# A change to a kernel

A Trainium2 kernel in raw Bass. Each change is traced through the code before it is run; then its result is given, and at the end why.

## The inputs

From the reference program:

~~~python
D_MODEL = 1024
BATCH = 1
SEQ = 512
DEPTH = 1
PLE_DIM = 256
SGU_WIDTH = D_MODEL
SGU_CHUNK = 128
SGU_GROUPS = 8
SGU_GROUP_WIDTH = SGU_WIDTH // SGU_GROUPS
V_DIM = 128
MLA_HEADS = D_MODEL // V_DIM
QK_NOPE = 128
QK_ROPE = 64
QK_DIM = QK_NOPE + QK_ROPE
Q_LORA = 384
KV_LORA = 256
ROPE_THETA = 10000.0
Q_BLOCK = 128
N_EXPERTS = 64
N_GROUPS = 8
EXPERTS_PER_GROUP = N_EXPERTS // N_GROUPS
TOPK_GROUPS = 4
TOP_K = 8
EXPERT_FF = 256
SHARED_FF = 256
ROUTED_SCALE = 2.5
NORM_EPS = 1e-6
LN_EPS = 1e-5
NEG_INF = -1e30
kernel_name = 'hybrid_sgu_mla_moe_block'
_drawn_inputs = setup_inputs
def setup_inputs(seed: int = 0) -> dict:
    key = jax.random.key(seed)
    ks = iter(jax.random.split(key, 48))
    f32 = jnp.float32
    L = DEPTH
    def nrm(shape, fan_in):
        return jax.random.normal(next(ks), shape, f32) * (fan_in ** -0.5)
    def gain(shape):
        return 1.0 + 0.05 * jax.random.normal(next(ks), shape, f32)
    def small(shape, s):
        return s * jax.random.normal(next(ks), shape, f32)
    in_width = sum(_in_sizes())
    x = jax.random.normal(next(ks), (BATCH, SEQ, D_MODEL), f32)
    p = jax.random.normal(next(ks), (L, BATCH, SEQ, PLE_DIM), f32)
    offsets = jax.random.randint(next(ks), (BATCH, 1), 0, 4096, dtype=jnp.int32)
    positions = offsets + jnp.arange(SEQ, dtype=jnp.int32)[None, :]
    return {
        'x': x,
        'p': p,
        'positions': positions,
        'g_mix': gain((L, D_MODEL)),
        'w_in': nrm((L, D_MODEL, in_width), D_MODEL),
        'sgu_ln_g': gain((L, SGU_WIDTH)),
        'sgu_ln_b': small((L, SGU_WIDTH), 0.02),
        'sgu_w': nrm((L, SGU_GROUPS, SGU_CHUNK, SGU_CHUNK), SGU_CHUNK),
        'sgu_b': small((L, SGU_GROUPS, SGU_CHUNK), 0.02),
        'mla_g_qa': gain((L, Q_LORA)),
        'mla_w_qb': nrm((L, Q_LORA, MLA_HEADS * QK_DIM), Q_LORA),
        'mla_g_kva': gain((L, KV_LORA)),
        'mla_w_kvb': nrm((L, KV_LORA, MLA_HEADS * (QK_NOPE + V_DIM)), KV_LORA),
        'qk_g_q_nope': gain((L, QK_NOPE)),
        'qk_g_k_nope': gain((L, QK_NOPE)),
        'qk_g_q_rope': gain((L, QK_ROPE)),
        'qk_g_k_rope': gain((L, QK_ROPE)),
        'w_o': nrm((L, D_MODEL, D_MODEL), D_MODEL),
        'g_ffn': gain((L, D_MODEL)),
        'w_router': nrm((L, D_MODEL, N_EXPERTS), D_MODEL),
        'b_router': small((L, N_EXPERTS), 0.01),
        'w_exp_gate': nrm((L, N_EXPERTS, D_MODEL, EXPERT_FF), D_MODEL),
        'w_exp_up': nrm((L, N_EXPERTS, D_MODEL, EXPERT_FF), D_MODEL),
        'w_exp_down': nrm((L, N_EXPERTS, EXPERT_FF, D_MODEL), EXPERT_FF),
        'w_sh_gate': nrm((L, D_MODEL, SHARED_FF), D_MODEL),
        'w_sh_up': nrm((L, D_MODEL, SHARED_FF), D_MODEL),
        'w_sh_down': nrm((L, SHARED_FF, D_MODEL), SHARED_FF),
        'g_ple_in': gain((L, D_MODEL)),
        'w_ple_gate': nrm((L, D_MODEL, D_MODEL), D_MODEL),
        'w_ple_proj': nrm((L, PLE_DIM, D_MODEL), PLE_DIM),
        'g_ple_out': gain((L, D_MODEL)),
    }
def setup_inputs(seed=0):
    import zlib
    import numpy as np
    out = dict(_drawn_inputs(seed))
    spreads = {}
    factors = {'qk_g_q_rope': 2.764, 'g_ple_in': 8.0, 'g_ple_out': 2.88}
    for name, (base, spread) in spreads.items():
        noise = np.random.default_rng([zlib.crc32(name.encode()), seed]).standard_normal(out[name].shape)
        drawn = base * np.exp(spread * noise) if base else spread * noise
        out[name] = jnp.asarray(drawn.astype(out[name].dtype))
    for name, factor in factors.items():
        out[name] = (out[name] * factor).astype(out[name].dtype)
    return out
~~~

## The kernel

This version passes the check below. Parts that the changes do not touch are left out, as marked.

~~~python
import concourse.bass as bass
from concourse import mybir
from contextlib import ExitStack
import numpy as np
def hybrid_block_kernel(nc, a, out):
    F32, F32R, BF16 = mybir.dt.float32, mybir.dt.float32r, mybir.dt.bfloat16
    I32, U32 = mybir.dt.int32, mybir.dt.uint32
    ALU, ACT, AX = mybir.AluOpType, mybir.ActivationFunctionType, mybir.AxisListType
    P = 128
    SEQ, D = a["x"].shape[1], a["x"].shape[2]
    NT, KD = SEQ // P, D // P
    PLE = a["p"].shape[3]
    G = a["sgu_w"].shape[1]
    QL, KVL = a["mla_w_qb"].shape[1], a["mla_w_kvb"].shape[1]
    NOPE, ROPE = a["qk_g_q_nope"].shape[1], a["qk_g_q_rope"].shape[1]
    H = a["mla_w_qb"].shape[2] // (NOPE + ROPE)
    QK, VD, HR = NOPE + ROPE, P, ROPE // 2
    E = a["w_router"].shape[2]
    FF = a["w_exp_gate"].shape[3]
# ... lines 20 to 22 left out
    EPS, LN_EPS, THETA = 1e-6, 1e-5, 10000.0
    BIG = 1e30
    LAT = QL + KVL + ROPE
    KQ, KKV, KF = QL // P, KVL // P, FF // P
    OFF_U, OFF_V, OFF_LAT, OFF_GA, OFF_GB = 0, D, 2 * D, 2 * D + LAT, 3 * D + LAT
    NA = H * NT
    RING = 4
    WGU, WDN = KD * 2 * FF, KF * D
    WEXP = WGU + WDN
# ... lines 32 to 34 left out
    h2_dram = nc.dram_tensor("h2_rows", (SEQ, D), F32, kind="Internal").ap()
    pn_dram = nc.dram_tensor("ple_rows", (SEQ, D), F32, kind="Internal").ap()
    y_dram = nc.dram_tensor("expert_rows", (SEQ * TOPK, D), F32, kind="Internal").ap()
    ctx = ExitStack()
    with ctx:
        def sb(name, width, dt=F32):
            return ctx.enter_context(nc.sbuf_tensor(name, [P, width], dt))
        def sb2(name, width):
            with nc.sbuf_tensor(name + "_r", [P, width], F32R) as alias:
                pass
            t = sb(name, width)
            return t, alias
        def sem(name):
            return ctx.enter_context(nc.semaphore(name))
        def v2(t, at, x, y):
            return t[:, at:at + x * y].rearrange("p (x y) -> p x y", x=x)
# ... lines 51 to 55 left out
        hT = v2(hT_, 0, KD, SEQ)
        V = v3(hT_, 0, NT, H, VD)
        hT_hi = v2(hT_r_, 0, KD, SEQ)
        win, win_r = sb2("win", 2 * 4096)
        ya_ = sb("ya", NT * D)
        ya = v2(ya_, 0, NT, D)
        xg = [ya_[:, i * D:(i + 1) * D] for i in range(2)]
        yo = [ya_[:, (2 + i) * D:(3 + i) * D] for i in range(2)]
        arena, arena_r = sb2("arena", RING * WEXP)
        base = 0
        def take(n):
            nonlocal base
            base += n
            return base - n
        o_qT = take(H * SEQ)
        o_kT = take(H * SEQ)
# ... lines 72 to 88 stand in the diff
        wsp = v2(arena, o_qrT, G, P)
        wspT = v2(arena, o_qrT + G * P, G, P)
        latT = v2(arena, o_latT, KQ + KKV, SEQ)
        lat = v2(arena, o_qc, NT, LAT)
        qc = [v3(arena, o_qc + i * NT * 2 * QK, NT, 2, QK) for i in range(2)]
# ... lines 94 to 113 stand in the diff
        xgT = v2(work, D, KD, P)
        sg = work[:, 2 * D:2 * D + FF]
# ... lines 116 to 122 stand in the diff
        ang = [v2(work, D + i * P, NT, HR) for i in range(6)]
        h3 = [work[:, i * D:(i + 1) * D] for i in range(2)]
        gt = work[:, 2 * D:3 * D]
        ident, tri, ones = sb("ident", P), sb("tri", P), sb("ones", P)
        identb, negmask = sb("identb", P, BF16), sb("negmask", P, BF16)
# ... lines 128 to 134 left out
        sm = sb("small", 208)
# ... lines 136 to 154 left out
        st = [sm[:, 44 + 4 * i:48 + 4 * i] for i in range(8)]
        ssl, msl = sm[:, 76:88], sm[:, 88:100]
# ... lines 157 to 164 left out
        rt_sc = v2(work, D, NT, E)
# ... lines 166 to 174 left out
        MT = work[0:E, 0:SEQ]
        cmp_ = work[:, 964:964 + NPASS_MAX]
        addt = sm[:, 176:180]
        pcol = sm[:, 192:193]
        bank = [ctx.enter_context(nc.psum_tensor(f"bank{i}", [P, 512], F32)) for i in range(8)]
# ... lines 180 to 185 stand in the diff
        rms_sq, rms_ms, rms_rt, rms_x = sem("rms_sq"), sem("rms_ms"), sem("rms_rt"), sem("rms_x")
        tr_done, tr_free = sem("tr_done"), [sem(f"tr_free{i}") for i in range(2)]
        pj_done, pj_free = sem("pj_done"), [sem(f"pj_free{i}") for i in range(4)]
        lat_sq, lat_ms, lat_rt, lat_n = sem("lat_sq"), sem("lat_ms"), sem("lat_rt"), sem("lat_n")
        ang_r, sincos, tables, kp_rot = sem("ang_r"), sem("sincos"), sem("tables"), sem("kp_rot")
        rows_ready, cols_done, cols_ready = sem("rows_ready"), sem("cols_done"), sem("cols_ready")
        hi_ready, lo_ready, whi_used, hT_hi_ready = sem("hi_ready"), sem("lo_ready"), sem("whi_used"), sem("hT_hi_ready")
        ga_sig = sem("gate_a_sigmoid")
        wsp_m = sem("wsp_masked")
        ln_ms, ln_rt, ln_x, ln_v = sem("ln_ms"), sem("ln_rt"), sem("ln_x"), sem("ln_v")
        qk_ms, qk_rt, qk_n, q_rot = sem("qk_ms"), sem("qk_rt"), sem("qk_n"), sem("q_rot")
        s_done, nm_ready, exp_done = sem("s_done"), sem("nm_ready"), sem("exp_done")
        pt_done, pt_ready, pv_done = sem("pt_done"), sem("pt_ready"), sem("pv_done")
        o_ready, ya_add = sem("o_ready"), sem("ya_add")
        ple_ms, ple_rt, ple_n = sem("ple_ms"), sem("ple_rt"), sem("ple_n")
        h2_n, h2_st, pn_st = sem("h2_n"), sem("h2_stored"), sem("pn_stored")
        rt_logit, rt_score, m_ready = sem("rt_logit"), sem("rt_score"), sem("m_ready")
        rk_done, ks_done, rank_ready, R_ready, nb_ready = sem("rk_done"), sem("ks_done"), sem("rank_ready"), sem("R_ready"), sem("nb_ready")
        sh_gu, sh_silu, sh_a, sh_at, sh_aT, sh_dn, sh_y = (sem(f"sh_{n}") for n in ("gu", "silu", "a", "at", "aT", "dn", "y"))
        held = sem("held")
        xg_zero = sem("xg_zero")
        w_gu = [sem(f"w_gu{r}") for r in range(RING)]
        w_dn = [sem(f"w_dn{r}") for r in range(RING)]
        sel_ready, tab_done, tab_sum, idx_ready = sem("sel_ready"), sem("tab_done"), sem("tab_sum"), sem("idx_ready")
        gath = [sem(f"gathered{i}") for i in range(2)]
        scat = [sem(f"scattered{i}") for i in range(2)]
        xt_done, xta, xtb = sem("xt_done"), sem("xt_evac_a"), sem("xt_evac_b")
        gu_done, silu_done, a_ready, at_done, at_ready = sem("gu_done"), sem("silu_done"), sem("a_ready"), sem("at_done"), sem("at_ready")
        dn_done, yA, yB = sem("dn_done"), sem("y_evac_a"), sem("y_evac_b")
        yt_ld = [sem(f"yt_loaded{t}") for t in range(NT)]
        pn_ld, yt_add, yt_red = sem("pn_loaded"), sem("yt_add"), sem("yt_red")
        f_sq, f_ms, f_rt, f_h3 = sem("f_sq"), sem("f_ms"), sem("f_rt"), sem("f_h3")
        g_done, g_sig, g_x, out_st = sem("g_done"), sem("g_sig"), sem("g_x"), sem("out_stored")
# ... lines 219 to 231 stand in the diff
            return (w % 2) * 4096
        def last_P(w):
            if w < W_Q:
                return 4 * (w + 1)
            if w < W_KV:
# ... lines 237 to 245 stand in the diff
            val = b * int(E * per_expert) + c if b is not None else c
            return val if q is None else q * int(RING * per_expert) + val
        w_in = a["w_in"][0]
        def bc(row, n):
            return row.rearrange("(o n) -> o n", o=1).broadcast_to([P, n])
        block = ctx.enter_context(nc.Block())
        @block.sync
        def _(sp):
# ... lines 254 to 260 stand in the diff
            def chunk(w, dst, src):
                if w >= 2:
                    free(w - 2)
                sp.dma_start(dst, src).then_inc(win_ready[w % 2], 16)
# ... lines 265 to 282 left out
            def expert(e, r, one=True):
                for g, name in enumerate(("w_exp_gate", "w_exp_up")):
                    src = a[name][0][e] if one else a[name][0][bass.ds(e, 1)].rearrange("o d f -> (o d) f")
                    sp.dma_start(arena[:, r * WEXP + g * KD * FF:r * WEXP + (g + 1) * KD * FF],
                                 src.rearrange("(p k) f -> p (k f)", p=P)).then_inc(w_gu[r], 16)
                src = a["w_exp_down"][0][e] if one else a["w_exp_down"][0][bass.ds(e, 1)].rearrange("o d f -> (o d) f")
                sp.dma_start(arena[:, r * WEXP + WGU:(r + 1) * WEXP],
# ... lines 290 to 302 stand in the diff
                sp.dma_start(win[:, at0:at0 + KD * FF],
# ... lines 304 to 314 stand in the diff
            with sp.Fori(1, E // RING) as q:
                for r in range(RING):
                    sp.wait_ge(dn_done, q * RING + (r - RING + 1))
                    expert(q * RING + r, r, one=False)
            sp.wait_ge(nb_ready, 1)
            n_pass = sp.value_load(nb_i, min_val=1, max_val=NPASS_MAX)
            with sp.If(n_pass > 1):
                with sp.Fori(1, n_pass) as b:
                    with sp.Fori(0, E // RING) as q:
                        for r in range(RING):
                            sp.wait_ge(dn_done, b * E + q * RING + (r - RING + 1))
# ... lines 326 to 340 left out
        def _(pool):
            steps = [0]
            def link(ins):
                steps[0] += 1
                ins.then_inc(pool_step, 1)
                pool.wait_ge(pool_step, steps[0])
# ... lines 347 to 402 left out
            for c in range(4):
# ... lines 404 to 406 left out
                else:
                    pool.wait_ge(tr_done, step_T(c - 1))
                z = qc[c % 2]
                rotate(z[:, :, :, NOPE:NOPE + HR], z[:, :, :, NOPE + HR:QK], tabq,
                       qrot[:, :, :, 0:HR], qrot[:, :, :, HR:ROPE], False).then_inc(q_rot, 1)
            for i in range(4):
                pool.wait_ge(pj_free[i], P_Q // 4)
            for n in range(NA):
                h, i = divmod(n, NT)
# ... lines 416 to 421 stand in the diff
            pool.wait_ge(nb_ready, 1)
            n_pass = pool.value_load(nb_i, min_val=1, max_val=NPASS_MAX)
            pool.wait_ge(xg_zero, 1)
            last_token, last_row = pool.to_reg(SEQ - 1), pool.to_reg(SEQ * TOPK - 1)
# ... lines 426 to 460 left out
        def _(act):
# ... lines 462 to 502 left out
            def evac(w, t):
                act.wait_ge(pj_done, 4 * w + t + 1)
                b_ = bank[t]
                half = slice((w % 2) * 512, (w % 2 + 1) * 512)
                if w == 0:
                    act.activation(lat[:, t, 0:QL], b_[:, 0:QL], ACT.Copy)
                    act.activation(trash(t * QL, QL), b_[:, 0:QL], ACT.Square,
                                   accum_out=ssl[:, t:t + 1]).then_inc(pj_free[t], 1)
                elif w == 1:
                    act.activation(lat[:, t, QL:LAT], b_[:, 0:KVL + ROPE], ACT.Copy)
                    act.activation(trash(NT * QL + t * KVL, KVL), b_[:, 0:KVL], ACT.Square,
                                   accum_out=ssl[:, NT + t:NT + t + 1])
                    act.activation(trash(NT * (QL + KVL) + t * ROPE, ROPE), b_[:, KVL:KVL + ROPE], ACT.Square,
                                   accum_out=ssl[:, 2 * NT + t:2 * NT + t + 1]).then_inc(pj_free[t], 1)
# ... lines 517 to 538 left out
            for i in range(2):
                T = T_WSP + i
# ... lines 541 to 543 left out
            for k in range(KQ + KKV + 1):
                T = T_LAT + k
# ... lines 546 to 551 left out
            for s in range(9):
                if s < 8:
                    for t in range(NT):
# ... lines 555 to 563 left out
                        b_ = bank[n % 4]
# ... lines 565 to 574 left out
                if 1 <= s <= 4:
                    c = s - 1
                    for h in range(2):
                        T = T_Q + 3 * c + h
# ... lines 579 to 584 left out
            for s in range(NA + 1):
                if s < NA:
# ... lines 587 to 591 left out
                    act.activation(probs[s % 2][:, 0:W], bank[s % 2][:, 0:W], ACT.Exp, bias=nm[:, s % 4:s % 4 + 1],
                                   accum_out=rs[:, s % 4:s % 4 + 1]).then_inc(exp_done, 1)
                if s >= 1:
                    n = s - 1
                    W = (n % NT + 1) * P
                    act.wait_ge(pt_done, n + 1)
# ... lines 598 to 646 stand in the diff
                        act.wait_ge(sh_dn, m - 2)
                    act.activation(aT[(m - 1) % 2], bank[4][:, 0:FF].rearrange("p (k q) -> p k q", k=KF),
                                   ACT.Copy).then_inc(sh_aT, 1)
            act.wait_ge(pn_st, 16 * NT)
            act.wait_ge(nb_ready, 1)
            n_pass = act.value_load(nb_i, min_val=1, max_val=NPASS_MAX)
            def step(b, q, j):
                free = q is None
                if not free or 0 <= j < E:
# ... lines 656 to 658 left out
                    act.activation(sg, bank[2 + j % 2][:, 0:FF], ACT.Silu).then_inc(silu_done, 1)
# ... lines 660 to 704 left out
        def _(dve):
            steps = [0]
            def link(ins):
                steps[0] += 1
                ins.then_inc(dve_step, 1)
                dve.wait_ge(dve_step, steps[0])
            def mean(dst, src, n, eps):
                return dve.tensor_scalar(dst, src, 1.0 / n, eps, ALU.mult, ALU.add)
            def rep(z, shape, axis):
                return z.unsqueeze(axis).broadcast_to(shape)
            def half_T(T):
                return bank[4 + T % 2][:, :].rearrange("p (k q) -> p k q", k=4)
# ... lines 717 to 720 left out
            dve.tensor_copy(sm[:, 0:NROW], bank[7][:, 0:NROW]).then_inc(cols_ready, 1)
            dve.wait_ge(cols_ready, 1)
            def h_evac(t):
# ... lines 724 to 731 stand in the diff
                    dve.wait_ge(hi_ready, KD * w + k + 1)
                    dve.scalar_tensor_tensor(v2(win_r, win_at(w), KD, n)[:, k, :], v2(win, win_at(w), KD, n)[:, k, :],
                                             gmix[:, k:k + 1], whi_r[:, k, 0:n].bitcast(F32), ALU.mult, ALU.subtract).then_inc(lo_ready, 1)
            for t in range(NT):
                dve.wait_ge(rms_sq, t + 1)
                mean(st[1][:, t:t + 1], st[0][:, t:t + 1], D, EPS).then_inc(rms_ms, 1)
                dve.wait_ge(rms_rt, t + 1)
                link(dve.reciprocal(st[3][:, t:t + 1], st[2][:, t:t + 1]))
                dve.tensor_scalar(hst[t], x[:, t, :], st[3][:, t:t + 1], None, ALU.mult).then_inc(rms_x, 1)
# ... lines 741 to 767 left out
            for i, (o, n) in enumerate(((0, QL), (QL, KVL), (QL + KVL, ROPE))):
                dst = lat[:, :, o:o + n]
# ... lines 770 to 785 left out
            for w in (6, 7):
                for t in range(NT):
# ... lines 788 to 790 left out
                    dst = ya[:, t, (w % 2) * 512:(w % 2 + 1) * 512]
                    dve.tensor_tensor(dst, dst, bank[t][:, :], ALU.mult).then_inc(pj_free[t], 1)
            split(9)
            for g in range(G):
                n = P_SGU + g
                dve.wait_ge(pj_done, n + 1)
                dst = ya[:, :, g * P:(g + 1) * P]
                dve.scalar_tensor_tensor(dst, bank[n % 4][:, :].rearrange("p (t c) -> p t c", t=NT),
                                         bsp[:, g:g + 1], dst, ALU.add, ALU.mult).then_inc(pj_free[n % 4], 1)
            for s in range(9):
# ... lines 801 to 809 left out
                if 1 <= s <= 4:
                    T = T_Q + 3 * (s - 1) + 2
                    dve.wait_ge(tr_done, T + 1)
                    dve.tensor_copy(qrT[:, s - 1, :], bank[4 + T % 2][:, :]).then_inc(tr_free[T % 2], 1)
                elif s >= 5:
                    for h in range(2):
                        T = T_K + 2 * (s - 5) + h
                        dve.wait_ge(tr_done, T + 1)
                        dve.tensor_copy(kT[:, 2 * (s - 5) + h, :], bank[4 + T % 2][:, :]).then_inc(tr_free[T % 2], 1)
                if s < 8:
# ... lines 820 to 825 left out
                    dve.tensor_tensor(z[:, :, 0:NOPE], z[:, :, 0:NOPE], rep(msq[:, 0:8], [P, 8, NOPE], 2),
                                      ALU.mult).then_inc(qk_n, 1)
            for s in range(NA + 2):
# ... lines 829 to 833 left out
                if s >= 2:
                    n = s - 2
                    h, i = divmod(n, NT)
                    dve.wait_ge(pv_done, n + 1)
                    link(dve.reciprocal(rinv[:, n % 4:n % 4 + 1], rs[:, n % 4:n % 4 + 1]))
                    if n >= 2:
# ... lines 840 to 877 stand in the diff
            link(last)
            dve.wait_ge(const_pool, 3)
            dve.wait_ge(rt_score, 1)
            link(dve.tensor_tensor(rt_sel, rt_sc, rep(brt[:, :], [P, NT, E], 1), ALU.add))
# ... lines 882 to 891 left out
            link(dve.tensor_reduce(gr, rt_gt, AX.X, ALU.add))
            link(dve.tensor_scalar(gm, gr, float(TOPG), None, ALU.is_lt))
            link(dve.tensor_scalar(gm, gm, BIG, -BIG, ALU.mult, ALU.add))
            sel4 = rt_sel.rearrange("p t (g e) -> p t g e", g=NG)
            link(dve.tensor_tensor(sel4, sel4, rep(gm, [P, NT, NG, EG], 3), ALU.add))
# ... lines 897 to 902 stand in the diff
            link(last)
            dve.tensor_tensor(rt_M, rt_rep, rt_sel, ALU.not_equal).then_inc(m_ready, 1)
            dve.wait_ge(m_ready, 1)
            link(dve.tensor_tensor(rt_sc, rt_sc, rt_M, ALU.mult))
            link(dve.tensor_reduce(rden, rt_sc, AX.X, ALU.add))
            link(dve.reciprocal(rden, rden))
            link(dve.tensor_scalar(rden, rden, ROUTED, None, ALU.mult))
            link(dve.tensor_tensor(rt_sc, rt_sc, rep(rden, [P, NT, E], 2), ALU.mult))
            for i in range(3):
                part = Rv[:, :, :, 6 + i].rearrange("p e t -> p t e")
# ... lines 913 to 918 stand in the diff
            dve.tensor_copy(Rv[:, :, :, 1], tile_)
# ... lines 920 to 945 stand in the diff
                dve.tensor_copy(MT[:, i * 256:(i + 1) * 256], bank[4 + T % 2][0:E, 0:256]).then_inc(tr_free[T % 2], 1)
            sh_hidden(2)
            dve.wait_ge(rk_done, 1)
# ... lines 949 to 951 left out
            dve.tensor_scalar(rank_[:, :], rank_[:, :], -1.0, None, ALU.add).then_inc(rank_ready, 1)
# ... lines 953 to 957 left out
            dve.tensor_scalar(nb_i, cmp_[0:1, 0:1], 1.0, None, ALU.add).then_inc(nb_ready, 1)
# ... lines 959 to 1022 left out
            for t in range(NT):
# ... lines 1024 to 1034 left out
                for half in range(2):
                    T = T_H3 + 2 * t + half
# ... lines 1037 to 1043 left out
        def _(pe):
            def transposes(T, srcs, rows=P):
                if T >= 2:
                    pe.wait_ge(tr_free[T % 2], T // 2)
                for i, src in enumerate(srcs):
                    last = pe.transpose(bank[4 + T % 2][0:rows, i * P:(i + 1) * P], src, ident[:, :])
                last.then_inc(tr_done, 1)
            def project(n, pairs, width):
                if n >= 4:
                    pe.wait_ge(pj_free[n % 4], n // 4)
                for i, (l, r) in enumerate(pairs):
                    last = pe.matmul(bank[n % 4][:, 0:width], l, r, start=(i == 0), stop=(i == len(pairs) - 1))
                return last
            def blocks(z, half):
                return [z[:, k * P:(k + 1) * P] for k in range(4 * half, 4 * half + 4)]
            def tok(t):
                return slice(t * P, (t + 1) * P)
# ... lines 1061 to 1067 left out
            def z_chunk(slot, width, free, before):
                lo = v2(win_r, win_at(slot), KD, width)
                for t in range(NT):
                    if free is None:
                        for i in range(2):
                            pe.wait_ge(tr_free[i], t + 1)
                    else:
                        pe.wait_ge(pj_free[t], free)
# ... lines 1076 to 1082 stand in the diff
                        last = pe.matmul(b_, x_lo, w_hi, start=False, stop=False)
                        if t == NT - 1:
                            last.then_inc(whi_used, 1)
                        last = pe.matmul(b_, x_hi, w_lo, start=False, stop=(k == KD - 1))
                    last.then_inc(pj_done, 1)
# ... lines 1088 to 1108 left out
            for s in range(9):
                if s < 8:
                    w = W_Q + s
                    pe.wait_ge(win_ready[w % 2], win_count(w))
                    nk, k0, width = (KQ, 0, 2 * QK) if s < 4 else (KKV, KQ, 512)
# ... lines 1114 to 1131 left out
            for s in range(NA + 2):
                if s < NA:
# ... lines 1134 to 1137 left out
                    b_ = bank[s % 2]
# ... lines 1139 to 1150 left out
                if s >= 2:
# ... lines 1152 to 1156 left out
                    for k in range(i + 1):
                        last = pe.matmul(bank[2 + n % 2][:, 0:VD], probsT[n % 2][:, tok(k)], V[:, k, h, :],
                                         start=(k == 0), stop=(k == i))
                    last.then_inc(pv_done, 1)
# ... lines 1161 to 1200 stand in the diff
            shgu = win[:, win_at(1):win_at(1) + WGU].rearrange("p (g k f) -> p k g f", g=2, k=KD)
            shdn = v2(win, win_at(0), KF, D)
            def gate_up(bk, xT, w):
                for k in range(KD):
# ... lines 1205 to 1216 left out
            for m in range(NT + 2):
# ... lines 1218 to 1221 left out
                if m == 2:
                    pe.wait_ge(m_ready, 1)
                    pe.wait_ge(sh_aT, 1)
                    for i in range(2):
                        T = T_MT + i
# ... lines 1227 to 1351 left out
~~~

## The check

Each version is built for the chip and then run in the instruction-level simulator with its race detector on. The run must end, and the outputs must be finite and agree with the reference within bounds. A version can fail by a data race, a semaphore race, a deadlock, NaN or inf, wrong values, a read of memory that it has not written, or a refusal by the build. The simulator fills memory that was never written with NaN and refuses most reads of bytes that still belong to an earlier tile.

## Change 1, to the kernel above

~~~diff
--- before.py
+++ after.py
@@ -72,17 +72,19 @@
         o_sigb = take(NT * D)
         o_qrT = take(H // 2 * SEQ)
         o_qc = take(2 * NT * 2 * QK)
+        o_kpeT = take(SEQ)
+        o_otmp = take(512)
+        o_tab = take(2 * 4 * NT * HR)
         o_sq = take(NT * 2 * QK)
-        o_spare = take(512)
-        o_tab = take(2 * 4 * NT * HR)
-        o_kpeT = take(SEQ)
+        take(512)
         o_latT = take((KQ + KKV) * SEQ)
         assert base <= RING * WEXP
         qT, kT = v2(arena, o_qT, H, SEQ), v2(arena, o_kT, H, SEQ)
         vbuf = v2(arena, o_qT, NT, D)
         whi_r = v2(arena_r, o_kT, KD, 512)
-        hT_lo = v2(arena_r, o_kpeT, KD, SEQ)
-        assert o_kpeT + KD * SEQ <= RING * WEXP
+        hT_lo = [(4, 6, v2(arena_r, o_kpeT, 2, SEQ)), (0, 4, v2(arena_r, o_latT, 4, SEQ)),
+                 (6, 8, v2(arena_r, o_latT + 4 * SEQ, 2, SEQ))]
+        assert o_latT + 6 * SEQ <= RING * WEXP
         sigb = v2(arena, o_sigb, NT, D)
         hst = [arena[:, o_sigb + i * D:o_sigb + (i + 1) * D] for i in range(4)]
         qrT = v2(arena, o_qrT, H // 2, SEQ)
@@ -94,20 +96,26 @@
         sqc = v3(arena, o_sq, NT, 2, QK)
         probs = [arena[:, o_qc + i * SEQ:o_qc + (i + 1) * SEQ] for i in range(2)]
         probsT = [arena[:, o_qc + (2 + i) * SEQ:o_qc + (3 + i) * SEQ] for i in range(2)]
-        otmp = [arena[:, o_sq + i * P:o_sq + (i + 1) * P] for i in range(2)]
+        otmp = [arena[:, o_otmp + i * P:o_otmp + (i + 1) * P] for i in range(2)]
         lng, lnb = arena[:, o_sq:o_sq + D], arena[:, o_sq + D:o_sq + 2 * D]
         kpeT = arena[:, o_kpeT:o_kpeT + SEQ]
         tabq = [v2(arena, o_tab + i * NT * HR, NT, HR) for i in range(4)]
         tabk = [v2(arena, o_tab + (4 + i) * NT * HR, NT, HR) for i in range(4)]
-        z3 = 3 * WEXP
-        gffn, gpo = arena[:, z3:z3 + D], arena[:, z3 + D:z3 + 2 * D]
-        h2s = [arena[:, z3 + (2 + i) * D:z3 + (3 + i) * D] for i in range(4)]
+        wpj = v2(arena, 0, PLE // P, D)
+        pT = v2(arena, PLE // P * D, PLE // P, SEQ)
+        o_psq = PLE // P * (D + SEQ)
+        mT = [[v2(arena_r, WEXP + (2 * part + i) * D, KD, P) for i in range(2)] for part in range(2)]
+        z2 = 2 * WEXP
+        gffn, gpo = arena[:, z2:z2 + D], arena[:, z2 + D:z2 + 2 * D]
+        h2s = [arena[:, z2 + (2 + i) * D:z2 + (3 + i) * D] for i in range(4)]
         wgu = [arena[:, r * WEXP:r * WEXP + WGU].rearrange("p (g k f) -> p k g f", g=2, k=KD)
                for r in range(RING)]
         wdn = [v2(arena, r * WEXP + WGU, KF, D) for r in range(RING)]
         YT = TOPK * D
         yt = [arena[:, (t % 3) * YT:(t % 3 + 1) * YT] for t in range(NT)]
-        work = sb("work", 3328)
+        work, work_r = sb2("work", 3328)
+        wo_at = [(arena_r, 3 * WEXP + i * 512) for i in range(WEXP // 512)] + [(work_r, D + i * 512) for i in range(4)]
+        wo_hi = [[t_[:, o:o + 512] for t_, o in wo_at[c * KD:(c + 1) * KD]] for c in range(2)]
         S_all = work[:, 0:SEQ].bitcast(BF16)
         S_ = [S_all[:, i * SEQ:(i + 1) * SEQ].rearrange("p (t q) -> p t q", t=NT)
               for i in range(2)]
@@ -116,7 +124,6 @@
         a_ = [v2(work, 2 * D + FF * (1 + i), KF, P) for i in range(2)]
         aT = [v2(work, 2 * D + FF * (3 + i), KF, P) for i in range(2)]
         pbuf = v2(work, 0, NT, PLE)
-        pT = v2(work, D, PLE // P, SEQ)
         rt = [v3(work, 2 * D + i * 256, NT, 2, HR) for i in range(2)]
         qrot = v3(work, 0, NT, 2, ROPE)
         kprot = v3(work, 512, NT, 2, ROPE)
@@ -180,6 +187,7 @@
         ld_x = [sem(f"x_loaded{t}") for t in range(NT)]
         ld_small, ld_pos, ld_wsp, ld_ln = sem("small_loaded"), sem("pos_loaded"), sem("wsp_loaded"), sem("ln_loaded")
         ld_late = sem("late_loaded")
+        ld_p, ld_pj, wo_hi_r, wo_lo_r, mT_hi = sem("p_loaded"), sem("proj_loaded"), sem("wo_hi_ready"), sem("wo_lo_ready"), sem("mT_hi_ready")
         win_ready = [sem(f"win_ready{i}") for i in range(2)]
         const_pool = sem("const_pool")
         dve_step, pool_step = sem("dve_step"), sem("pool_step")
@@ -219,13 +227,13 @@
         T_H, T_WSP, T_LAT, T_KPE, T_Q = 0, 2 * NT, 2 * NT + 2, 2 * NT + 2 + KQ + KKV, 2 * NT + 3 + KQ + KKV
         T_K = T_Q + 3 * (H // 2)
         T_M = T_K + H
-        T_P = T_M + 2 * NT
-        T_H2 = T_P + PLE // P
-        T_MT = T_H2 + 2 * NT
+        T_H2 = T_M + 2 * NT
+        T_P = T_H2 + 2 * (NT - 1)
+        T_MT = T_P + PLE // P + 2
         T_H3 = T_MT + 2
         assert T_H3 % 2 == 0 and T_H2 % 2 == 0
         P_SGU, P_Q, P_KV, P_WO, P_PLE = 40, 48, 64, 80, 88
-        W_Q, W_KV, W_WO, W_PROJ, W_SHGU, W_SHDN, W_GATE = 10, 14, 18, 20, 21, 22, 23
+        W_Q, W_KV, W_WO, W_SHDN, W_SHGU, W_GATE = 10, 14, 18, 20, 21, 22
         def chunk_width(w):
             return (QL, KVL + ROPE)[w] if w < 2 else 512
         def win_at(w):
@@ -237,9 +245,11 @@
                 return P_Q + 4 * (w - W_Q + 1)
             if w < W_WO:
                 return P_KV + 4 * (w - W_KV + 1)
-            return P_WO + 4 * (w - W_WO + 1) if w < W_PROJ else P_PLE + 2 * NT
+            return P_PLE
         def win_count(w):
             return 16 * (w // 2 + 1) + (16 if w % 2 and w >= W_SHGU else 0)
+        def T_h2(t):
+            return T_H2 + 2 * t if t < NT - 1 else T_P + PLE // P
         def step_T(s):
             return T_Q + 3 * (s + 1) if s < 4 else T_K + 2 * (s - 3)
         def at(b, q, per_expert, c):
@@ -254,7 +264,7 @@
             for t in range(NT):
                 sp.dma_start(x[:, t, :], a["x"][0, t * P:(t + 1) * P, :]).then_inc(ld_x[t], 16)
             def free(w):
-                if w < W_SHGU:
+                if w < W_SHDN:
                     sp.wait_ge(pj_done, last_P(w))
                 else:
                     sp.wait_ge(sh_gu if w == W_SHGU else sh_dn, NT)
@@ -290,13 +300,10 @@
                              src.rearrange("(p k) f -> p (k f)", p=P)).then_inc(w_dn[r], 16)
             sp.wait_ge(ya_add, NA)
             sp.wait_ge(kp_rot, 1)
-            sp.dma_start(pbuf, a["p"][0, 0].rearrange("(t q) n -> q t n", q=P)).then_inc(ld_late, 16)
             sp.dma_start(gffn, bc(a["g_ffn"][0], D)).then_inc(ld_late, 16)
             sp.dma_start(gpo, bc(a["g_ple_out"][0], D)).then_inc(ld_late, 16)
-            expert(0, 0)
-            chunk(W_PROJ, v2(win, win_at(W_PROJ), PLE // P, D),
-                  a["w_ple_proj"][0].rearrange("(k p) n -> p k n", p=P))
-            expert(1, 1)
+            sp.dma_start(pbuf, a["p"][0, 0].rearrange("(t q) n -> q t n", q=P)).then_inc(ld_p, 16)
+            sp.dma_start(wpj, a["w_ple_proj"][0].rearrange("(k p) n -> p k n", p=P)).then_inc(ld_pj, 16)
             free(W_SHGU - 2)
             for g, name in enumerate(("w_sh_gate", "w_sh_up")):
                 at0 = win_at(W_SHGU) + g * KD * FF
@@ -304,11 +311,15 @@
                              a[name][0].rearrange("(p k) f -> p (k f)", p=P)).then_inc(win_ready[1], 16)
             chunk(W_SHDN, win[:, win_at(W_SHDN):win_at(W_SHDN) + WDN],
                   a["w_sh_down"][0].rearrange("(p k) f -> p (k f)", p=P))
-            expert(2, 2)
+            expert(1, 1)
+            for i in range(4):
+                sp.wait_ge(pj_free[i], P_PLE // 4 + 2)
+            expert(0, 0)
+            expert(3, 3)
             sp.wait_ge(h2_st, 16 * NT)
             sp.wait_ge(tr_done, T_MT)
             sp.wait_ge(ple_n, NT)
-            expert(3, 3)
+            expert(2, 2)
             for c in range(2):
                 chunk(W_GATE + c, v2(win, win_at(W_GATE + c), KD, 512),
                       a["w_ple_gate"][0][:, c * 512:(c + 1) * 512].rearrange("(k p) n -> p k n", p=P))
@@ -416,6 +427,21 @@
                 pool.wait_ge(o_ready, n + 1)
                 dst = ya[:, i, h * VD:(h + 1) * VD]
                 pool.tensor_tensor(dst, dst, otmp[n % 2], ALU.add).then_inc(ya_add, 1)
+                (c, k), low_part = divmod(n // 2, KD), n % 2
+                if n == 0:
+                    pool.wait_ge(tr_done, T_K)
+                if k == 0 and not low_part:
+                    pool.wait_ge(win_ready[c], win_count(W_WO + c))
+                w_ = v2(win, win_at(c), KD, 512)[:, k, :]
+                if not low_part:
+                    pool.tensor_copy(wo_hi[c][k], w_).then_inc(wo_hi_r, 1)
+                else:
+                    pool.wait_ge(wo_hi_r, n // 2 + 1)
+                    pool.tensor_tensor(v2(win_r, win_at(c), KD, 512)[:, k, :], w_, wo_hi[c][k].bitcast(F32),
+                                       ALU.subtract).then_inc(wo_lo_r, 1)
+            for t in range(NT):
+                pool.wait_ge(ple_n, t + 1)
+                pool.dma_start(pn_dram[t * P:(t + 1) * P, :], ya[:, t, :]).then_inc(pn_st, 16)
             pool.wait_ge(pn_st, 16 * NT)
             pool.memset(ya_[:, 0:2 * D], 0.0).then_inc(xg_zero, 1)
             pool.wait_ge(h2_st, 16 * NT)
@@ -598,49 +624,60 @@
                     if n >= 2:
                         act.wait_ge(pv_done, n - 1)
                     act.activation(probsT[n % 2][:, 0:W], bank[4 + n % 2][:, 0:W], ACT.Copy).then_inc(pt_ready, 1)
-            for T in range(T_M, T_M + 2 * NT, 2):
-                t = (T - T_M) // 2
-                act.wait_ge(tr_done, T + 1)
+            def mT_evac(t):
+                for half in range(2):
+                    T = T_M + 2 * t + half
+                    act.wait_ge(tr_done, T + 1)
+                    act.activation(mT[0][t % 2][:, 4 * half:4 * half + 4, :],
+                                   bank[4 + T % 2][:, :].rearrange("p (k q) -> p k q", k=4), ACT.Copy).then_inc(mT_hi, 1)
+            def x_rms(t):
+                for half in range(2):
+                    n = P_WO + 2 * t + half
+                    act.wait_ge(pj_free[n % 4], n // 4 + 1)
+                act.activation(h2s[t], x[:, t, :], ACT.Square, accum_out=st[0][:, t:t + 1]).then_inc(rms_sq, 1)
+                act.wait_ge(rms_ms, NT + t + 1)
+                act.activation(st[2][:, t:t + 1], st[1][:, t:t + 1], ACT.Sqrt).then_inc(rms_rt, 1)
+            def h2T_evac(t):
+                act.wait_ge(tr_done, T_h2(t) + 1)
+                act.dma_start(h2_dram[t * P:(t + 1) * P, :], h2s[t]).then_inc(h2_st, 16)
                 act.activation(hT[:, 0:4, t * P:(t + 1) * P], bank[4][:, :].rearrange("p (k q) -> p k q", k=4),
                                ACT.Copy).then_inc(tr_free[0], 1)
+            def ple_evac(n):
+                t, half = divmod(n, 2)
+                act.wait_ge(pj_done, P_PLE + n + 1)
+                b_ = bank[(P_PLE + n) % 4]
+                act.activation(ya[:, t, half * 512:(half + 1) * 512], b_[:, :], ACT.Copy)
+                act.activation(arena[:, o_psq + (n % 4) * 512:o_psq + (n % 4 + 1) * 512], b_[:, :], ACT.Square, accum_out=ssl[:, n:n + 1]).then_inc(pj_free[(P_PLE + n) % 4], 1)
+            mT_evac(0)
+            mT_evac(1)
+            for t in range(NT):
+                if t + 2 < NT:
+                    mT_evac(t + 2)
+                x_rms(t)
+                if t >= 1:
+                    h2T_evac(t - 1)
             for k in range(PLE // P):
                 T = T_P + k
                 act.wait_ge(tr_done, T + 1)
                 act.activation(pT[:, k, :], bank[4 + T % 2][:, :], ACT.Copy).then_inc(tr_free[T % 2], 1)
-            for t in range(NT):
-                act.wait_ge(pj_free[t], P_PLE // 4)
-                act.activation(h2s[t], x[:, t, :], ACT.Square, accum_out=st[0][:, t:t + 1]).then_inc(rms_sq, 1)
-            act.wait_ge(rms_ms, NT + 1)
-            act.activation(st[2], st[1], ACT.Sqrt).then_inc(rms_rt, 1)
-            for n in range(2 * NT):
-                t, half = divmod(n, 2)
-                act.wait_ge(pj_done, P_PLE + n + 1)
-                if n == 0:
-                    act.wait_ge(tr_done, T_P)
-                b_ = bank[(P_PLE + n) % 4]
-                act.activation(ya[:, t, half * 512:(half + 1) * 512], b_[:, :], ACT.Copy)
-                act.activation(work[:, (0, 512, 2 * D, 2 * D + 512)[n % 4]:][:, 0:512], b_[:, :], ACT.Square, accum_out=ssl[:, n:n + 1]).then_inc(pj_free[(P_PLE + n) % 4], 1)
-            act.wait_ge(ple_ms, 1)
-            act.activation(st[6], st[5], ACT.Sqrt).then_inc(ple_rt, 1)
-            for t in range(NT):
-                act.wait_ge(h2_n, t + 1)
-                act.dma_start(h2_dram[t * P:(t + 1) * P, :], h2s[t]).then_inc(h2_st, 16)
-            for T in range(T_H2, T_H2 + 2 * NT, 2):
-                t = (T - T_H2) // 2
-                act.wait_ge(tr_done, T + 1)
-                act.activation(hT[:, 0:4, t * P:(t + 1) * P], bank[4][:, :].rearrange("p (k q) -> p k q", k=4),
-                               ACT.Copy).then_inc(tr_free[0], 1)
+            for n in range(4):
+                ple_evac(n)
+            h2T_evac(NT - 1)
+            for n in range(4, 6):
+                ple_evac(n)
             act.wait_ge(rt_logit, 1)
             act.activation(rt_sc, bank[7][:, 0:NT * E].rearrange("p (t e) -> p t e", t=NT), ACT.Sigmoid).then_inc(rt_score, 1)
-            for t in range(NT):
-                act.wait_ge(ple_n, t + 1)
-                act.dma_start(pn_dram[t * P:(t + 1) * P, :], ya[:, t, :]).then_inc(pn_st, 16)
+            for n in range(6, 2 * NT):
+                ple_evac(n)
             for m in range(NT + 1):
                 if m < NT:
                     act.wait_ge(sh_gu, m + 1)
                     if m >= 1:
                         act.wait_ge(sh_a, m)
                     act.activation(sg, bank[2 + m % 2][:, 0:FF], ACT.Silu).then_inc(sh_silu, 1)
+                if m == 1:
+                    act.wait_ge(ple_ms, 1)
+                    act.activation(st[6], st[5], ACT.Sqrt).then_inc(ple_rt, 1)
                 if m >= 1:
                     act.wait_ge(sh_at, m)
                     if m >= 3:
@@ -724,8 +761,12 @@
                 for half in range(2):
                     T = T_H + 2 * t + half
                     dve.wait_ge(hT_hi_ready, T + 1)
-                    ks, q = slice(4 * half, 4 * half + 4), slice(t * P, (t + 1) * P)
-                    dve.tensor_tensor(hT_lo[:, ks, q], half_T(T), hT_hi[:, ks, q].bitcast(F32), ALU.subtract).then_inc(tr_free[T % 2], 1)
+                    q = slice(t * P, (t + 1) * P)
+                    for k0, k1, lo in hT_lo:
+                        if k0 // 4 == half:
+                            last = dve.tensor_tensor(lo[:, :, q], half_T(T)[:, k0 % 4:k0 % 4 + k1 - k0, :],
+                                                     hT_hi[:, k0:k1, q].bitcast(F32), ALU.subtract)
+                    last.then_inc(tr_free[T % 2], 1)
             def split(w):
                 n = chunk_width(w)
                 for k in range(KD):
@@ -840,38 +881,51 @@
                         dve.wait_ge(ya_add, n - 1)
                     dve.scalar_tensor_tensor(otmp[n % 2], bank[2 + n % 2][:, 0:VD], rinv[:, n % 4:n % 4 + 1],
                                              sigb[:, i, h * VD:(h + 1) * VD], ALU.mult, ALU.mult).then_inc(o_ready, 1)
-            for T in range(T_M + 1, T_M + 2 * NT, 2):
-                t = (T - T_M) // 2
-                dve.wait_ge(tr_done, T + 1)
-                dve.tensor_copy(hT[:, 4:8, t * P:(t + 1) * P], half_T(T)).then_inc(tr_free[1], 1)
-            for c in range(2):
-                for t in range(NT):
-                    n = P_WO + 4 * c + t
+            def by_block(z):
+                return z.rearrange("q (p k) -> q p k", k=KD)
+            def mT_low(t):
+                for half in range(2):
+                    T = T_M + 2 * t + half
+                    dve.wait_ge(mT_hi, 2 * t + half + 1)
+                    ks = slice(4 * half, 4 * half + 4)
+                    dve.tensor_tensor(mT[1][t % 2][:, ks, :], half_T(T), mT[0][t % 2][:, ks, :].bitcast(F32),
+                                      ALU.subtract).then_inc(tr_free[T % 2], 1)
+            def h2T_evac(t):
+                dve.wait_ge(tr_done, T_h2(t) + 2)
+                dve.tensor_copy(hT[:, 4:8, t * P:(t + 1) * P], half_T(1)).then_inc(tr_free[1], 1)
+            mT_low(0)
+            mT_low(1)
+            for t in range(NT):
+                for c in range(2):
+                    n = P_WO + 2 * t + c
                     dve.wait_ge(pj_done, n + 1)
                     dst = x[:, t, c * 512:(c + 1) * 512]
                     dve.tensor_tensor(dst, dst, bank[n % 4][:, :], ALU.add).then_inc(pj_free[n % 4], 1)
-            dve.wait_ge(rms_sq, 2 * NT)
-            mean(st[1], st[0], D, EPS).then_inc(rms_ms, 1)
-            dve.wait_ge(rms_rt, NT + 1)
-            link(dve.reciprocal(st[3], st[2]))
-            dve.wait_ge(ld_late, 48)
-            def by_block(z):
-                return z.rearrange("q (p k) -> q p k", k=KD)
-            for t in range(NT):
+                if t + 2 < NT:
+                    mT_low(t + 2)
+                if t >= 1:
+                    h2T_evac(t - 1)
+                dve.wait_ge(rms_sq, NT + t + 1)
+                mean(st[1][:, t:t + 1], st[0][:, t:t + 1], D, EPS).then_inc(rms_ms, 1)
+                dve.wait_ge(rms_rt, NT + t + 1)
+                link(dve.reciprocal(st[3][:, t:t + 1], st[2][:, t:t + 1]))
+                if t == 0:
+                    dve.wait_ge(ld_late, 32)
                 dve.scalar_tensor_tensor(h2s[t].rearrange("q (k p) -> q p k", k=KD), by_block(x[:, t, :]),
                                          st[3][:, t:t + 1], by_block(gffn), ALU.mult, ALU.mult).then_inc(h2_n, 1)
-            dve.wait_ge(pj_free[3], P_PLE // 4 + 2)
-            link(dve.tensor_reduce(st[4], v2(sm, 76, NT, 2), AX.X, ALU.add))
-            mean(st[5], st[4], D, EPS).then_inc(ple_ms, 1)
-            dve.wait_ge(ple_rt, 1)
-            link(dve.reciprocal(st[7], st[6]))
-            for T in range(T_H2 + 1, T_H2 + 2 * NT, 2):
-                t = (T - T_H2) // 2
-                dve.wait_ge(tr_done, T + 1)
-                dve.tensor_copy(hT[:, 4:8, t * P:(t + 1) * P], half_T(T)).then_inc(tr_free[1], 1)
-            for t in range(NT):
-                dve.scalar_tensor_tensor(ya[:, t, :], ya[:, t, :], st[7][:, t:t + 1], gpo,
-                                         ALU.mult, ALU.mult).then_inc(ple_n, 1)
+            h2T_evac(NT - 1)
+            def sh_hidden(m):
+                dve.wait_ge(sh_silu, m + 1)
+                if m >= 2:
+                    dve.wait_ge(sh_at, m - 1)
+                hidden(m, None).then_inc(sh_a, 1)
+            def hidden(j, w):
+                dst = a_[j % 2].rearrange("q k p -> q p k")
+                up = bank[2 + j % 2][:, FF:2 * FF].rearrange("q (p k) -> q p k", k=KF)
+                s_ = sg.rearrange("q (p k) -> q p k", k=KF)
+                if w is None:
+                    return dve.tensor_tensor(dst, s_, up, ALU.mult)
+                return dve.scalar_tensor_tensor(dst, s_, w, up, ALU.mult, ALU.mult)
             link(dve.memset(low, 0.0))
             for g in range(1, NG):
                 last = dve.memset(low[:, g, 0:g], 1.0)
@@ -897,6 +951,7 @@
             for t in range(NT):
                 last = dve.max(t8[:, t, :], rt_sel[:, t, :])
             link(last)
+            sh_hidden(0)
             for t in range(NT):
                 last = dve.match_replace(out=rt_rep[:, t, :], in_to_replace=t8[:, t, :],
                                          in_values=rt_sel[:, t, :], imm_value=-3e38)
@@ -913,6 +968,15 @@
                 link(dve.tensor_copy(part, rt_sc))
                 if i < 2:
                     link(dve.tensor_tensor(rt_sc, rt_sc, part, ALU.subtract))
+            sh_hidden(1)
+            dve.wait_ge(pj_free[3], P_PLE // 4 + 2)
+            link(dve.tensor_reduce(st[4], v2(sm, 76, NT, 2), AX.X, ALU.add))
+            mean(st[5], st[4], D, EPS).then_inc(ple_ms, 1)
+            dve.wait_ge(ple_rt, 1)
+            link(dve.reciprocal(st[7], st[6]))
+            for t in range(NT):
+                dve.scalar_tensor_tensor(ya[:, t, :], ya[:, t, :], st[7][:, t:t + 1], gpo,
+                                         ALU.mult, ALU.mult).then_inc(ple_n, 1)
             tile_ = addt.unsqueeze(1).broadcast_to([P, E, NT])
             within = pcol.unsqueeze(2).broadcast_to([P, E, NT])
             dve.tensor_copy(Rv[:, :, :, 0], within)
@@ -920,26 +984,12 @@
             dve.memset(Rv[:, :, :, 2], 0.0)
             dve.tensor_scalar(Rv[:, :, :, 3], within, float(TOPK), None, ALU.mult)
             dve.tensor_scalar(Rv[:, :, :, 4], tile_, float(TOPK), None, ALU.mult)
-            def sh_hidden(m):
-                dve.wait_ge(sh_silu, m + 1)
-                if m >= 2:
-                    dve.wait_ge(sh_at, m - 1)
-                hidden(m, None).then_inc(sh_a, 1)
-            def hidden(j, w):
-                dst = a_[j % 2].rearrange("q k p -> q p k")
-                up = bank[2 + j % 2][:, FF:2 * FF].rearrange("q (p k) -> q p k", k=KF)
-                s_ = sg.rearrange("q (p k) -> q p k", k=KF)
-                if w is None:
-                    return dve.tensor_tensor(dst, s_, up, ALU.mult)
-                return dve.scalar_tensor_tensor(dst, s_, w, up, ALU.mult, ALU.mult)
             def sh_out(m):
                 dve.wait_ge(sh_dn, m + 1)
                 for half in range(2):
                     dst = x[:, m, half * 512:(half + 1) * 512]
                     last = dve.tensor_tensor(dst, dst, bank[6 + half][:, :], ALU.add)
                 last.then_inc(sh_y, 1)
-            sh_hidden(0)
-            sh_hidden(1)
             for i in range(2):
                 T = T_MT + i
                 dve.wait_ge(tr_done, T + 1)
@@ -1076,7 +1126,8 @@
                     for k in range(KD):
                         if t == 0:
                             pe.wait_ge(lo_ready, before + k + 1)
-                        x_hi, x_lo = hT_hi[:, k, tok(t)], hT_lo[:, k, tok(t)]
+                        x_hi = hT_hi[:, k, tok(t)]
+                        x_lo = [lo_[:, k - k0, tok(t)] for k0, k1, lo_ in hT_lo if k0 <= k < k1][0]
                         w_hi, w_lo = whi_r[:, k, 0:width], lo[:, k, :]
                         b_ = bank[t][:, 0:width]
                         pe.matmul(b_, x_hi, w_hi, start=(k == 0), stop=False)
@@ -1161,40 +1212,55 @@
             pe.wait_ge(ya_add, NA)
             pe.wait_ge(pt_ready, NA)
             pe.wait_ge(o_ready, NA)
-            for t in range(NT):
+            def merged_T(t):
                 for half in range(2):
                     transposes(T_M + 2 * t + half, blocks(ya[:, t, :], half))
-            pe.wait_ge(ld_late, 48)
-            for k in range(PLE // P):
-                transposes(T_P + k, [pbuf[:, t, k * P:(k + 1) * P] for t in range(NT)])
-            for i in range(2):
-                pe.wait_ge(tr_free[i], T_P // 2)
-            for c in range(2):
-                w = W_WO + c
-                pe.wait_ge(win_ready[w % 2], win_count(w))
-                rhs = v2(win, win_at(w), KD, 512)
-                for t in range(NT):
-                    project(P_WO + 4 * c + t, [(hT[:, k, tok(t)], rhs[:, k, :]) for k in range(KD)],
-                            512).then_inc(pj_done, 1)
-            for i in range(2):
-                pe.wait_ge(tr_free[i], T_H2 // 2)
-            pe.wait_ge(win_ready[W_PROJ % 2], win_count(W_PROJ))
-            rhs = v2(win, win_at(W_PROJ), PLE // P, D)
-            for n in range(2 * NT):
-                t, half = divmod(n, 2)
-                project(P_PLE + n, [(pT[:, k, tok(t)], rhs[:, k, half * 512:(half + 1) * 512])
-                                    for k in range(PLE // P)], 512).then_inc(pj_done, 1)
-            for t in range(NT):
+            def h2_T(t):
                 pe.wait_ge(h2_n, t + 1)
                 for half in range(2):
-                    transposes(T_H2 + 2 * t + half, blocks(h2s[t], half))
-            for i in range(2):
-                pe.wait_ge(tr_free[i], T_MT // 2)
-            for t in range(NT):
+                    transposes(T_h2(t) + half, blocks(h2s[t], half))
+            def logits(t):
+                for i in range(2):
+                    pe.wait_ge(tr_free[i], T_h2(t) // 2 + 1)
                 for k in range(KD):
                     last = pe.matmul(bank[7][:, t * E:(t + 1) * E], hT[:, k, tok(t)], wr[:, k * E:(k + 1) * E],
                                      start=(k == 0), stop=(k == KD - 1))
-            last.then_inc(rt_logit, 1)
+                return last
+            merged_T(0)
+            merged_T(1)
+            wo_lo = [v2(win_r, win_at(c), KD, 512) for c in range(2)]
+            for t in range(NT):
+                for i in range(2):
+                    pe.wait_ge(tr_free[i], T_M // 2 + t + 1)
+                for c in range(2):
+                    if t == 0:
+                        pe.wait_ge(wo_lo_r, KD * (c + 1))
+                    pairs = []
+                    for k in range(KD):
+                        hi, lo = mT[0][t % 2][:, k, :], mT[1][t % 2][:, k, :]
+                        pairs += [(hi, wo_hi[c][k]), (lo, wo_hi[c][k]), (hi, wo_lo[c][:, k, :])]
+                    project(P_WO + 2 * t + c, pairs, 512).then_inc(pj_done, 1)
+                if t + 2 < NT:
+                    merged_T(t + 2)
+                if t >= 1:
+                    h2_T(t - 1)
+            logits(0)
+            logits(1)
+            pe.wait_ge(ld_p, 16)
+            for k in range(PLE // P):
+                transposes(T_P + k, [pbuf[:, t, k * P:(k + 1) * P] for t in range(NT)])
+            logits(2)
+            for i in range(2):
+                pe.wait_ge(tr_free[i], T_P // 2 + 1)
+            pe.wait_ge(ld_pj, 16)
+            for n in range(2 * NT):
+                if n == 4:
+                    h2_T(NT - 1)
+                if n == 6:
+                    logits(NT - 1).then_inc(rt_logit, 1)
+                t, half = divmod(n, 2)
+                project(P_PLE + n, [(pT[:, k, tok(t)], wpj[:, k, half * 512:(half + 1) * 512])
+                                    for k in range(PLE // P)], 512).then_inc(pj_done, 1)
             for i in range(4):
                 pe.wait_ge(pj_free[i], P_PLE // 4 + 2)
             pe.wait_ge(win_ready[1], win_count(W_SHGU))
~~~

### Trace

1. Hunks in order.
- Arena: `o_kpeT`, `o_otmp`, `o_tab` move before `o_sq`, and `hT_lo` splits into three pieces.
- `otmp` moves. `wpj`, `pT`, `o_psq` and `mT` are new. `gffn`/`gpo`/`h2s` move to ring slot 2. `work` gets an F32R alias, and `wo_hi` spans slot 3 plus `work`.
- Five semaphores are added. T numbering becomes T_M, T_H2, T_P, last h2, T_MT. `W_PROJ` goes, and SHDN=20, SHGU=21, GATE=22.
- SP: `ld_p`, `ld_pj`, and a new expert order. Pool: w_o hi/lo split and the `pn_dram` stores.
- ACT, DVE and PE: per-token-tile w_o, RMS, h2 and logits, with a 3-term product. `sh_hidden(0/1)` and `ple_n` move into routing.

2. Layout in words: WEXP=6144, arena 24576. qT 0, kT 4096, sigb 8192, qrT 12288, qc 14336, kpeT 17408, otmp 17920, tab 18432, sq 19456, spare 20992, latT 21504..24064. `hT_lo` is 17408..18432, 21504..23552 and 23552..24576, so the assert holds with equality. `lng`/`lnb` take 19456..21504 and touch neither `hT_lo` nor tab. As before, `hT_lo` shares bytes with kpeT and latT, which come later on PE; `otmp` is new under it but is first written in attention. The location of `trash` is left out.

3. Does the `hT_lo` split index correctly? Half 0 takes (0,4) from PSUM rows 0..4. Half 1 takes (4,6) from 0..2 and (6,8) from 2..4. PE picks the piece with `k0 <= k < k1`, so all eight k map once. The increment sits on the last DVE write; the Trainium skill gives VectorE a strict FIFO.

4. Pool split. n=0: c=0,k=0, copy to `wo_hi[0][0]` at 18432 (tabq). n=1: waits `wo_hi_r`≥1 and writes the low part in place. n=16: c=1,k=0, waits `win_ready[1]`≥160. n=31: waits 16, and `wo_lo_r` reaches 16. win_count(18)=16·10=160 and win_count(19)=160, matching ten loads per slot. Could tab, sq or latT still be read? Every trip follows `pool.wait_ge(o_ready, n + 1)`. The first o_ready follows DVE's norm loop and PE's first PV matmul, hence all projections. Tabs are read by Pool's own rotations, upstream of the same chain. `work` 1024..3072 held `ang` and `rt`, both finished.

5. Must the w_o chunks be loaded before `sp.wait_ge(ya_add, NA)`? Otherwise Pool would hang. The SP lines from that wait on are printed and hold no w_o load, so it stands in the omitted lines ahead of it.

6. `mT` occupies 6144..10240, over kT and sigb. PE starts `merged_T(0)` after `ya_add`, `pt_ready` and `o_ready` reach NA=32, and ACT writes only after `tr_done`. Matmuls complete in program order by the skill's TensorE page, so kT reads are over; sigb reads end with o_ready. Slot t%2 is reused at t=2 after `tr_done` of T_M+4, which PE issues behind tile 0's matmuls.

7. T order on PE: T_M..+3, +4,+5 (t=0), +6,+7 then T_H2 (t=1), T_H2+2, T_H2+4, T_P=T_H2+6, T_P+1, then T_h2(3)=T_P+2,+3, with T_MT=T_P+4. There are no gaps. Each T gets one `tr_free`: DVE for both merged halves (after ACT by `mT_hi`), ACT even and DVE odd for h2, ACT for both pT.

8. Deadlock at t=1? PE: products 82,83, `merged_T(3)` needing T_M/2+3 (`mT_low(2)`), then `h2_T(0)` needing h2_n 1 and `mT_low(3)`. DVE at t=0 adds, does `mT_low(2)` and raises h2_n to 1; at t=1 it adds, does `mT_low(3)` and waits for T_H2+1's transpose. ACT does `mT_evac(3)`, `x_rms(1)`, `h2T_evac(0)`. `x_rms(1)` needs DVE's mean, which waits for PE transposes that no pending ACT work blocks.

9. Tail: `logits(2)` waits T_h2(2)/2+1 = T_H2/2+3. PLE products n=0..3 need pj_free 22, given by 84..87. At n=4, `h2_T(3)` needs h2_n 4 and tr_free T_P/2+1. Products 4,5 use banks freed by `ple_evac(0)` and `(1)`. Before n=6, `logits(3)` needs `h2T_evac(3)`, which ACT does after `ple_evac(3)`. `rt_logit` comes before ACT's sigmoid, and `ple_evac(6)` after it. Bank 7's `start` clears bits only, and each earlier 64-column group is finished.

10. RMS counts: `rms_sq`, `rms_ms` and `rms_rt` stand at 4, and waits are 5..8. ACT waits `pj_free` 21 for 80,81 and 22 for 86,87, so both halves of x are added. h2s Square scratch is overwritten by DVE after `rms_sq`. `ld_late` has two loads, 32, matching its wait; PE's old 48 wait is replaced by `ld_p`.

11. Shared expert circle? DVE `sh_hidden(0)` needs silu(0), which ACT issues after `ple_evac(7)`; that does not wait for routing. DVE then raises `m_ready`, and `sh_hidden(1)` needs silu(1), issued before ACT waits `ple_ms`. DVE raises `ple_ms`, ACT answers `ple_rt`, then does aT; PE at m=2 finds `m_ready` and `sh_aT`. SP waits `ple_n` only after both shared weight loads are issued. This ends. Whether routing scratch lies in `a_`'s words 2304..2816 is in omitted lines.

12. Ring loads. `free(19)` waits pj_done 88, ending mT, wo_lo and wo_hi reads; expert 1 follows. Experts 0 and 3 wait pj_free 24, ending wpj, pT and psq (3072..5120). Expert 2 waits h2_st 64, T_MT and ple_n 4, ending gpo and h2s. win_count(20)=176, (21)=192, (22)=192, (23)=208 match the loads.

13. `pn_dram` stores now issue from Pool after `ple_n`, and both Pool and ACT wait `pn_st` for all 64; Pool's memset of `ya_` follows. New operands: Pool works only in SBUF, DVE's `mT_low` has one PSUM input, and products pair F32R with F32R at 512 columns. The product hi·hi+lo·hi+hi·lo loses only lo·lo. How Pool rounds an F32R output the Trainium skill does not say.

14. Weighing: no fault appears in the printed counts, orders or overlays. The riskiest new access is Pool's write of `wo_hi` over tab, sq, latT and `work` during attention, closed by `pool.wait_ge(o_ready, n + 1)`. What remains is omitted routing scratch and Pool's F32R output. The forecast is a pass.

Verdict before the run: it passes the check (chance of passing: 77 in 100).

### Result

The version passed the check.

## Why change 1 passed

A near version failed with a data race:

~~~text
RaceCondition: Single-core race (core 0)
WRITE(work) without proper synchronization with prior op WRITE(work) which is Activation instruction #363, but this WRITE is only synchronized with Activation instructions through #359.
Prior Instruction I-1463 : ACT Activation out=[dt.float32@work_set+512:[[3328, 128], [1, 512]], dt.float32@small_set+77:[[208, 128], [1, 1]]] in=[dt.float32@bank1_set:[[512, 128], [1, 512]], 0, 1, 0] func=ActivationFunctionType.Square  update:S[pj_free1]++1
Current Instruction I-2488 : DVE Memset out=[dt.float32@work_set+900:[[3328, 128], [1, 64]]] mode=Const constant=0  update:S[dve_step]++1
~~~

From that version to this one:

~~~diff
--- before.py
+++ after.py
@@ -104,4 +104,5 @@
         wpj = v2(arena, 0, PLE // P, D)
         pT = v2(arena, PLE // P * D, PLE // P, SEQ)
+        o_psq = PLE // P * (D + SEQ)
         mT = [[v2(arena_r, WEXP + (2 * part + i) * D, KD, P) for i in range(2)] for part in range(2)]
         z2 = 2 * WEXP
@@ -312,5 +313,6 @@
                   a["w_sh_down"][0].rearrange("(p k) f -> p (k f)", p=P))
             expert(1, 1)
-            sp.wait_ge(pj_done, P_PLE + 2 * NT)
+            for i in range(4):
+                sp.wait_ge(pj_free[i], P_PLE // 4 + 2)
             expert(0, 0)
             expert(3, 3)
@@ -646,5 +648,5 @@
                 b_ = bank[(P_PLE + n) % 4]
                 act.activation(ya[:, t, half * 512:(half + 1) * 512], b_[:, :], ACT.Copy)
-                act.activation(work[:, (0, 512, 2 * D, 2 * D + 512)[n % 4]:][:, 0:512], b_[:, :], ACT.Square, accum_out=ssl[:, n:n + 1]).then_inc(pj_free[(P_PLE + n) % 4], 1)
+                act.activation(arena[:, o_psq + (n % 4) * 512:o_psq + (n % 4 + 1) * 512], b_[:, :], ACT.Square, accum_out=ssl[:, n:n + 1]).then_inc(pj_free[(P_PLE + n) % 4], 1)
             mT_evac(0)
             mT_evac(1)
@@ -668,6 +670,4 @@
             for n in range(6, 2 * NT):
                 ple_evac(n)
-            act.wait_ge(ple_ms, 1)
-            act.activation(st[6], st[5], ACT.Sqrt).then_inc(ple_rt, 1)
             for m in range(NT + 1):
                 if m < NT:
@@ -676,4 +676,7 @@
                         act.wait_ge(sh_a, m)
                     act.activation(sg, bank[2 + m % 2][:, 0:FF], ACT.Silu).then_inc(sh_silu, 1)
+                if m == 1:
+                    act.wait_ge(ple_ms, 1)
+                    act.activation(st[6], st[5], ACT.Sqrt).then_inc(ple_rt, 1)
                 if m >= 1:
                     act.wait_ge(sh_at, m)
~~~

The riskiest place is the PLE Square scratch. Before the change, DVE ran `dve.wait_ge(pj_free[3], P_PLE // 4 + 2)` ahead of `link(dve.memset(low, 0.0))`, so the Squares written into `work` were over first. The change moves that wait behind `sh_hidden(1)`.

What then precedes the memset is `h2T_evac(NT - 1)`. Its transposes are issued before product n=4 and wait only for `h2_n` and the `tr_free` of the pT copies, so they prove nothing about `ple_evac(1)`.

The near version kept the scratch in `work`. The message pairs ACT's Square (`bank1`, `small` column 77, so n=1, words 512 to 1024) with a 64-word DVE memset at 900, likely `low`. DVE was ordered only through #359; the Square is #363. The message supplies the rule: a write needs a sync path from another engine's prior write to the same bytes.

Here the Square goes to `arena[:, o_psq + ...`, words 3072 to 5120. Expert 0's load reuses them only after `sp.wait_ge(pj_free[i], P_PLE // 4 + 2)`, and the Square itself carries that increment; the near version's `pj_done` would leave the last four Squares uncovered.

The near version also had ACT wait `ple_ms` before the first Silu, while DVE raises it after `sh_hidden(1)`: a circle, which the message does not report. The wait at `m == 1` follows the second Silu.

On a chip. No chip run of this version is shown, and a pass in the simulator leaves that open.

The trace in hindsight. The forecast was right. Step 12 covers the arena side: psq at 3072..5120, closed by pj_free 24. Step 11 closes the `ple_ms` circle.

On recount, two remarks are false, and neither bears on the forecast. Step 1 calls `pT` new, but the diff moves it from `work` to the arena. Step 5 says the SP lines from the wait on are printed, but the last of them fall in the left-out lines 326 to 340; its conclusion holds, since `free(W_SHGU - 2)` already needs the w_o products.

The gap is that no step asks what now orders `memset(low, 0.0)` after ACT's Squares, although the diff moves the `pj_free[3]` wait past it. Moving the scratch out of `work` is what answers it.

Step 5 inferred the w_o loads from left-out lines. Step 11 left the routing scratch open, and step 13 left open Pool's F32R output. The pass settles all three for the simulator only.

To carry over. When a change moves a semaphore wait later on an engine's queue, list the reads and writes that it used to precede and check that each still has an ordering path or no longer shares bytes (in PSUM, a bank and quadrant). Check too that a later reuse of scratch has an ordering path from the scratch writer itself, not only from the matmul that fed it.
